# A change to a kernel

A Trainium2 kernel in raw Bass. Each change is traced through the code before it is run; then its result is given, and at the end why.

## The inputs

From the reference program:

~~~python
D_MODEL = 1024
BATCH = 1
SEQ = 512
DEPTH = 1
HEAD_DIM = 64
ATTN_SCALE = HEAD_DIM ** -0.5
SWA_Q_HEADS = 8
SWA_KV_HEADS = 2
SWA_GROUP = SWA_Q_HEADS // SWA_KV_HEADS
SWA_WINDOW = 128
SWA_BLOCK = 128
MOBA_HEADS = 8
MOBA_BLOCK = 256
MOBA_TOPK = 3
MOBA_Q_CHUNK = 32
NUM_BUCKETS = 32
MAX_EXACT = NUM_BUCKETS // 2
MAX_DISTANCE = 2048
N_ATTN_HEADS = SWA_Q_HEADS + MOBA_HEADS
SWA_Q_W = SWA_Q_HEADS * HEAD_DIM
SWA_KV_W = SWA_KV_HEADS * HEAD_DIM
MOBA_W = MOBA_HEADS * HEAD_DIM
N_BRANCHES = 2
IN_WIDTHS = (SWA_Q_W, SWA_KV_W, SWA_KV_W, MOBA_W, MOBA_W, MOBA_W, D_MODEL, D_MODEL)
IN_TOTAL = SWA_Q_W + 2 * SWA_KV_W + 3 * MOBA_W + N_BRANCHES * D_MODEL
D_FF = 4 * D_MODEL
N_MOD = 6
RMS_EPS = 1e-6
DEPTH_2 = 2
N_EVEN = (DEPTH_2 + 1) // 2
N_ODD = DEPTH_2 // 2
MIX_W = D_MODEL
A_WIDTH = MIX_W // 2
A_GROUPS = 8
A_GDIM = A_WIDTH // A_GROUPS
CHUNK = 128
B_WIDTH = MIX_W // 2
B_HEADS = 8
B_HDIM = B_WIDTH // B_HEADS
QBLOCK = 128
C_HEADS = 4
C_V = MIX_W // C_HEADS
def setup_inputs(seed=0):
    out = dict(first_inputs(seed))
    for name, value in second_inputs(seed + 1).items():
        if name != "x":
            out[name + "_2"] = value
    return out
def setup_inputs(seed=0):
    import zlib
    import numpy as np
    out = dict(_drawn_inputs(seed))
    spreads = {}
    factors = {'norm1_g': 7.591,
     'norm2_g': 2.879,
     'attn_sinks': 64.0,
     'sg_ln_g_2': 4.029,
     'sg_ln_b_2': 8.0,
     'sb_q_norm_g_2': 6.675,
     'sb_k_norm_g_2': 6.704,
     'od_conv_b_2': 8.0,
     'od_i_b_2': 64.0,
     'od_out_norm_g_2': 3.662}
    for name, (base, spread) in spreads.items():
        noise = np.random.default_rng([zlib.crc32(name.encode()), seed]).standard_normal(out[name].shape)
        drawn = base * np.exp(spread * noise) if base else spread * noise
        out[name] = jnp.asarray(drawn.astype(out[name].dtype))
    for name, factor in factors.items():
        out[name] = (out[name] * factor).astype(out[name].dtype)
    return out
~~~

## The kernel

This version passes the check below. Parts that the changes do not touch are left out, as marked.

~~~python
import itertools
from contextlib import ExitStack
import numpy as np
import concourse.bass as bass
from concourse import mybir
P = 128
S = 512
KT = 8
F32 = mybir.dt.float32
F32R = mybir.dt.float32r
ALU = mybir.AluOpType
ACT = mybir.ActivationFunctionType
# ... lines 13 to 31 left out
def chunk_plan():
# ... lines 33 to 52 left out
    plan += [("eu", n) for n in range(4)]
# ... lines 54 to 104 left out
def build(nc, W, X, CV, PAR, CON, OH, LNG, LNB, SGB, SGW, RB, OUT):
    scr = nc.dram_tensor("bias_scratch", (16, 640), F32)
    with ExitStack() as ctx:
# ... lines 108 to 110 left out
        A, B = [[sb(f"R{b}{p}", [P, KT, S], F32R) for p in "hl"] for b in range(2)]
# ... lines 112 to 119 left out
        TMP = sb("TMP", [P, 4, S])
# ... lines 121 to 211 left out
        def tensor(e):
# ... lines 213 to 237 left out
            def vgemm_part(tag, c0, c, x, banks, after):
# ... lines 239 to 241 left out
                for tt, b in enumerate(banks):
                    if c == 0:
                        open_bank(b)
                    for kk in range(2):
# ... lines 246 to 254 left out
                        elif last:
# ... lines 256 to 285 left out
            def first_projections():
                gemm([(("qa", n), WIDE[n], ("qkv", n + 1)) for n in range(3)], A,
                     lambda k: ("h1_lo", k + 1) if k < 7 else ("h1_lo7", 1))
                gemm([(("qa", 3), 5, ("qkv", 4))], A)
# ... lines 290 to 294 left out
                gemm([(("ka", 0), 0, ("qkv", 5))], A)
                gemm([(("va", 0), 1, ("qkv", 6))], A)
                for c in range(4):
                    vgemm_part("vb", 0, c, A, (2, 3, 4, 5), ("tok", 0))
# ... lines 299 to 388 left out
            def gb(n):
                gemm([(("gb", n), n % 2 if n < 2 else WIDE[n % 4], ("gb", n + 1))], A)
            def attention():
                e.wait_ge(sem["d_con2"], 16)
                for n in range(NP + 1):
                    p = n - 1
                    if n < NP:
                        scores(n)
                        gemm([(SIDE[2 * n], 0, ("side", 2 * n + 1))], A)
# ... lines 398 to 405 left out
                    if n < NP:
                        gemm([(SIDE[2 * n + 1], 1, ("side", 2 * n + 2))], A)
# ... lines 408 to 413 left out
            def merge():
# ... lines 415 to 428 left out
                for n in range(0, 8):
                    if n == 0:
                        gemm([(("wo", j), WIDE[j], ("res_x", RES["wo"] + j + 1)) for j in range(2)], A, lambda k: ("br_lo", k + 1))
                    elif n > 1:
                        gemm([(("wo", n), WIDE[n % 4], ("res_x", RES["wo"] + n + 1))], A)
# ... lines 434 to 439 left out
            def mlp(tag, x, dst, ready, norm):
                mid = None if norm is None else lambda: sums(norm)
                for blk in range(4):
                    for n in range(8):
# ... lines 444 to 449 left out
                        elif i > 1:
# ... lines 451 to 568 left out
            def even():
# ... lines 570 to 581 left out
                for n in range(10):
# ... lines 583 to 585 left out
                    elif n < 8:
# ... lines 587 to 592 left out
                    elif n in (1, 3, 5):
# ... lines 594 to 597 left out
                        else:
                            gemm([(("eu", 0), 0, ("u_rr", 1))], B)
                        head_apply(c)
                    elif n in (2, 4):
                        gemm([even_job(n + 3, 1)], B)
                    elif n < 9:
                        gemm([(("eu", n - 5), (n - 5) % 2, ("u_rr", n - 4))], B)
# ... lines 605 to 610 left out
                gemm([(("ewo", j), WIDE[2 + j], ("res_x", RES["ewo"] + j + 1)) for j in range(2)], A,
                     lambda k: ("u_lo", k + 1) if k < 4 else ("o_lo", 8 + k - 3))
                for j in range(2, 8):
                    gemm([(("ewo", j), WIDE[(2 + j) % 4], ("res_x", RES["ewo"] + j + 1))], A)
# ... lines 615 to 657 left out
            def odd():
# ... lines 659 to 697 left out
                gemm([(("owo", j), WIDE[2 + j], ("res_x", RES["owo"] + j + 1)) for j in range(2)], A, lambda k: ("ol", k + 1),
                     lambda: ml_c(3), 3)
                for j in range(2, 8):
                    gemm([(("owo", j), WIDE[(2 + j) % 4], ("res_x", RES["owo"] + j + 1))], A)
# ... lines 702 to 706 left out
            mlp("m0", B, A, lambda k: ("h2_lop" if k % 2 else "h2_lo", k // 2 + 1), None)
            even()
            mlp("m1", B, A, lambda k: ("flo", FOLD["ewo"] + k + 1), 3)
            odd()
            mlp("m2", B, A, lambda k: ("flo", FOLD["owo"] + k + 1), 5)
        def scalar(e):
# ... lines 713 to 741 left out
            def start():
# ... lines 743 to 753 left out
                for k in range(KT):
# ... lines 755 to 761 left out
                    e.activation(A[0][:, k, :], TMP[:, k % 4, :], ACT.Copy).then_inc(sem["h1_hi"])
# ... lines 763 to 849 left out
            def merge():
                for n in range(8):
                    hi()
                    e.wait_ge(sem["mrg"], 3 * n + 3)
                    e.activation(A[0][:, n, :], TMP[:, 2 * n % 4, :], ACT.Copy).then_inc(sem["br_hi"])
# ... lines 855 to 858 left out
            def norm2():
                sqrt(NS[:, 1, 0:4], RS[1] + 1)
                for k in range(KT):
                    j = k % 4
                    e.wait_ge(sem["nrm1"], k + 1)
                    if k % 2 == 0:
                        e.activation(B[0][:, k, :], TMP[:, j, :], ACT.Identity,
                                     bias=mod_col(24 + k)).then_inc(sem["h2_hi"])
                    else:
                        e.activation(TMP[:, j, :], TMP[:, j, :], ACT.Identity,
                                     bias=mod_col(24 + k)).then_inc(sem["h2_sh"])
                        e.wait_ge(sem["h2_sh"], k // 2 + 1)
                        e.activation(B[0][:, k, :], TMP[:, j, :], ACT.Copy).then_inc(sem["h2_hi"])
            def mlp(tag, norm, then=None):
                base = MLP[tag]
                for blk in range(4):
                    for n in range(8):
                        i = 8 * blk + n
                        j, b = i % 4, WIDE[(16 * blk + n) % 4]
                        if norm is None:
                            e.wait_ge(sem["mm"], NO[tag + "i", i] + 1)
                            if i > 3:
                                e.wait_ge(sem["mlp_lo"], base + i - 3)
                            e.activation(TMP[:, j, :], ps(b), ACT.Relu).then_inc(sem["mlp_rr"])
                            e.wait_ge(sem["mlp_sq"], base + i + 1)
                            e.activation(A[0][:, n, :], TMP[:, j, :], ACT.Copy).then_inc(sem["mlp_hi"])
                            if i:
                                hi(2 if i == 1 else 1)
                        else:
                            if i == 0:
                                sqrt(NS[:, norm, 0:4], RS[norm] + 1)
                                hi(2)
                                bring(norm)
                            if i > 2:
                                hi()
                            e.wait_ge(sem["mlp_rr"], base + i + 1)
                            e.activation(TMP[:, j, :], TMP[:, j, :], ACT.Square).then_inc(sem["mlp_sq"])
                            e.wait_ge(sem["mlp_sq"], base + i + 1)
                            e.activation(A[0][:, n, :], TMP[:, j, :], ACT.Copy).then_inc(sem["mlp_hi"])
                    for n in range(8):
                        i = 8 * blk + n
                        if blk == 3 and then is not None:
                            if norm is None:
                                then(n)
                                hi()
                            else:
                                hi()
                                then(n)
                        else:
                            hi()
                if then is not None and norm is not None:
                    hi()
            def m0_then(k):
                fold(k, gs[:, k:k + 1], ("mlp_x", MLP["m0"] + 25 + k))
                if k == 0:
                    e.activation(SQ[:], XT[:, 0, :], ACT.Square).then_inc(sem["sq"])
                    e.activation(SQ2, XT[:, 0, :], ACT.Square, scale=pc("final", 0)).then_inc(sem["sqf"])
                    return
                j, j2 = (2 * k) % 4, (2 * k + 1) % 4
                if k > 2:
                    e.wait_ge(sem["ssq"], 14 + k - 2)
                e.activation(TMP[:, j, :], XT[:, k, :], ACT.Square).then_inc(sem["sq"])
                if k > 2:
                    e.wait_ge(sem["ssqf"], k - 2)
                e.activation(TMP[:, j2, :], XT[:, k, :], ACT.Square, scale=pc("final", k)).then_inc(sem["sqf"])
            def even_sq(m):
                e.wait_ge(sem["eqk"], m + 1)
                if m > 1:
                    e.wait_ge(sem["hss"], m - 1)
                e.activation(TMP[:, m % 2, :], QKE[m], ACT.Square).then_inc(sem["hsq"])
            def st_exp(h):
                e.wait_ge(sem["zd"], 3 * h + 3)
                e.activation(ZR[h % 4], ZR[h % 4], ACT.Exp).then_inc(sem["za"])
            def st_soft_exp(h):
                e.wait_ge(sem["nab"], h + 1)
                e.activation(SPR[h % 2], SPR[h % 2], ACT.Exp).then_inc(sem["sxp"])
            def st_soft_ln(h):
                e.wait_ge(sem["sxp"], h + 1)
                e.activation(SPR[h % 2], SPR[h % 2], ACT.Ln, bias=1.0).then_inc(sem["sln"])
            def eu(n):
# ... lines 939 to 944 stand in the diff
                sqrt(NS[:, 5, 0:4], RS[2] + 1)
                sqrt(NS[:, 6, 0:4], RS[2] + 6)
                hi(2)
                bring(2)
                even_sq(0)
                even_sq(1)
                hi()
                head_sqrt(0)
                hi(2)
                e.wait_ge(sem["rs"], RS[2] + 8)
                for tt in range(4):
                    if tt < 3:
                        e.wait_ge(sem["vmm"], 3 + tt + 1)
                    else:
                        e.wait_ge(sem["mm"], NO["evg", 3] + 1)
                    e.activation(VG[:, tt, :], ps((4, 5, 0, 1)[tt]), ACT.Gelu_apprx_tanh,
                                 scale=NS[:, 6, tt:tt + 1]).then_inc(sem["tok"])
                hi(2)
                for tt in range(4):
                    e.wait_ge(sem["ln"], 3 * tt + 3)
                    e.activation(st[:, tt, 9:10], st[:, tt, 8:9], ACT.Sqrt).then_inc(sem["lsq"])
                hi(2)
                for tt in range(4):
                    if tt < 3:
                        e.wait_ge(sem["vmm"], 6 + tt + 1)
                    else:
                        e.wait_ge(sem["mm"], NO["ev", 3] + 1)
                    e.activation(VE[:, tt, :], ps((4, 5, 0, 1)[tt]), ACT.Identity,
                                 scale=NS[:, 6, tt:tt + 1]).then_inc(sem["tok"])
                hi()
                for n in range(10):
# ... lines 976 to 986 stand in the diff
                        if n > 1:
                            st_exp(n - 2)
                        st_soft_exp(n)
# ... lines 990 to 996 stand in the diff
                    elif n < 5:
                        even_sq(n + 3)
                    elif n < 9:
                        eu(n - 5)
                    if n >= 3 and n % 2:
                        m = (n - 3) // 2
                        close(A[0][:, 4 + m, :], ("spv", m + 1))
                hi()
                for k in range(8):
                    fold(k, pc("mlp0", k), ("res_x", RES["ewo"] + k + 1))
                    square(3, k, ("res_x", RES["ewo"] + k + 1))
                    if k:
                        hi(2 if k == 1 else 1)
            def conv(o):
                n = OQK[o]
                e.wait_ge(sem["c_rr"], o + 1)
                e.activation(TMP[:, o % 4, :], CT[:, o % 2, 3:515], ACT.Identity, scale=pc("convw", 4 * n + 3),
                             bias=pc("convb", n)).then_inc(sem["cv0"])
            def silu(o):
                e.wait_ge(sem["cv"], 3 * o + 3)
                e.activation(QK[:, OQK[o], :], TMP[:, o % 4, :], ACT.Silu).then_inc(sem["silu"])
            def v_odd(half):
                for tt in range(4):
                    if tt < 3:
                        e.wait_ge(sem["vmm"], 9 + 3 * half + tt + 1)
                    else:
                        e.wait_ge(sem["mm"], NO["ov", 4 * half + 3] + 1)
                    e.activation(VO[:, tt, 512 * half:512 * half + 512], ps((1, 4, 5, 0)[tt]), ACT.Identity,
                                 scale=NS[:, 4, tt:tt + 1]).then_inc(sem["tok"])
            def ml_a(h):
                q, j = h % 2, 2 + h % 2
                e.wait_ge(sem["dm"], h + 1)
                if h > 1:
                    e.wait_ge(sem["dd"], h - 1)
                for i in range(4):
                    ac = acol[:, 4 * i + h:4 * i + h + 1]
                    e.activation(WR[:, q, OFF[i]:OFF[i] + 128], TMP[:, j, 128 * i:128 * i + 128], ACT.Exp,
                                 bias=ac).then_inc(sem["wx"])
                    if i < 3:
                        e.activation(WR[:, q, OFF[i] + 128:OFF[i] + WID[i]], NMB[:, h, 128 * (i + 1):512], ACT.Exp,
                                     bias=ac).then_inc(sem["wx"])
            def ml_b(h):
                q = h % 2
                for e_, b in ((0, 5), (1, 7)):
                    e.wait_ge(sem["nd"], 2 * h + e_ + 1)
                    if h > 1:
                        e.wait_ge(sem["mhn"], 4 * (h - 2) + 3)
                    e.activation(HTR[q][:, e_, :], ps(b), ACT.Copy).then_inc(sem["num"])
                    if h:
                        e.wait_ge(sem["mb2"], h)
                    e.activation(TMP[:, e_, :], ps(b), ACT.Square).then_inc(sem["msq"])
            def ml_c(h):
                for k in (2 * h, 2 * h + 1):
                    e.wait_ge(sem["mhn"], 2 * k + 2)
                    e.activation(A[0][:, k, :], TMP[:, 2 + k % 2, :], ACT.Copy).then_inc(sem["oh"])
            def og(n):
                hi()
                o = OG[:, n % 2, :]
                e.wait_ge(sem["og_rr"], n + 1)
                e.activation(o, o, ACT.Sigmoid).then_inc(sem["og"])
            def odd():
                sqrt(NS[:, 4, 0:4], RS[4] + 1)
                hi(2)
                bring(4)
                conv(0)
                for o in range(1, 8):
                    conv(o)
                    hi()
                    silu(o - 1)
                silu(7)
                hi()
                e.wait_ge(sem["gt"], 6)
                e.activation(t2r, t2r, ACT.Exp).then_inc(sem["gx"])
                e.wait_ge(sem["gx"], 1)
                e.activation(t2r, t2r, ACT.Ln, bias=1.0).then_inc(sem["gx"])
                hi(2)
                v_odd(0)
                hi(2)
                e.wait_ge(sem["gtr"], 1)
                e.wait_ge(sem["ac"], 1)
# ... lines 1077 to 1125 left out
        def vector(e):
# ... lines 1127 to 1160 left out
            def rest(dst, k, src, hi_done, done):
                e.wait_ge(sem[hi_done[0]], hi_done[1])
                e.tensor_tensor(dst[1][:, k, :], src, r32(dst[0][:, k, :]), ALU.subtract).then_inc(sem[done])
# ... lines 1164 to 1171 left out
            def start():
# ... lines 1173 to 1186 left out
                rest(A, 7, TMP[:, 3, :], ("h1_hi", 8), "h1_lo7")
# ... lines 1188 to 1265 left out
            def merge():
                for n in range(8):
# ... lines 1268 to 1278 left out
                    rest(A, n, TMP[:, j, :], ("br_hi", n + 1), "br_lo")
# ... lines 1280 to 1307 left out
            def mlp(tag, norm, then=None):
                base = MLP[tag]
                for blk in range(4):
                    for n in range(8):
                        i = 8 * blk + n
                        j, b = i % 4, WIDE[(16 * blk + n) % 4]
                        if norm is None:
                            e.wait_ge(sem["mlp_rr"], base + i + 1)
                            e.tensor_tensor(TMP[:, j, :], TMP[:, j, :], TMP[:, j, :], ALU.mult).then_inc(sem["mlp_sq"])
                            rest(A, n, TMP[:, j, :], ("mlp_hi", base + i + 1), "mlp_lo")
                            if i:
                                lo(2 if i == 1 else 1)
                        else:
# ... lines 1321 to 1329 left out
                            rest(A, n, TMP[:, j, :], ("mlp_hi", base + i + 1), "mlp_lo")
# ... lines 1331 to 1342 left out
                        if norm is None:
                            lo()
                if then is not None and norm is not None:
                    lo()
            def m0_then(k):
                fold(k, gs[:, k:k + 1], "m0")
                if k:
                    j, j2 = (2 * k) % 4, (2 * k + 1) % 4
                    e.wait_ge(sem["sq"], 16 + k + 1)
                    e.wait_ge(sem["ssq"], 14 + k - 1)
                    e.tensor_tensor(SQ[:], SQ[:], TMP[:, j, :], ALU.add).then_inc(sem["ssq"])
                    e.wait_ge(sem["sqf"], k + 1)
                    if k > 1:
                        e.wait_ge(sem["ssqf"], k - 1)
                    e.tensor_tensor(SQ2, SQ2, TMP[:, j2, :], ALU.add).then_inc(sem["ssqf"])
            def sums_both():
                na, nb, done = NS[:, 5, 0:4], NS[:, 6, 0:4], sem["rs"]
                e.wait_ge(sem["ss"], 4)
                e.tensor_scalar(na, PSB[6][:, 0:4], 1.0 / 1024, EPS, ALU.mult, ALU.add).then_inc(done)
                e.tensor_scalar(nb, PSB[6][:, 4:8], 1.0 / 1024, None, ALU.mult).then_inc(done)
                e.wait_ge(sem["sqrt"], 3)
                e.reciprocal(na, na).then_inc(done)
                e.wait_ge(done, RS[2] + 3)
                e.tensor_tensor(nb, nb, na, ALU.mult).then_inc(done)
                e.wait_ge(done, RS[2] + 4)
                e.tensor_tensor(nb, nb, na, ALU.mult).then_inc(done)
                e.wait_ge(done, RS[2] + 5)
                e.tensor_scalar(nb, nb, EPS, None, ALU.add).then_inc(done)
                e.wait_ge(sem["sqrt"], 4)
                e.reciprocal(nb, nb).then_inc(done)
                e.wait_ge(done, RS[2] + 7)
                e.tensor_tensor(nb, nb, na, ALU.mult).then_inc(done)
            def even_rr(m, b):
                e.wait_ge(sem["mm"], NO[TODO[m]] + 1)
                e.tensor_tensor(QKE[m], ps(b), SQ[:], ALU.mult).then_inc(sem["eqk"])
            def head_norm(c):
                for m in (2 * c, 2 * c + 1):
                    mul, add = (1.0, 64 * EPS) if m % 2 == 0 else (1.0 / 64, EPS)
                    e.wait_ge(sem["hss"], 2 * c + 2)
                    e.tensor_scalar(HN[:, 8 * m:8 * m + 8], PSB[2][:, 8 * m:8 * m + 8], mul, add, ALU.mult,
                                    ALU.add).then_inc(sem["hn"])
            def head_recip(c):
                h = HN[:, 16 * c:16 * c + 16]
                e.wait_ge(sem["hsqrt"], c + 1)
                e.reciprocal(h, h).then_inc(sem["hn"])
            def head_apply(c):
                for m, b in ((2 * c, 3), (2 * c + 1, 7)):
                    e.wait_ge(sem["hspr"], m + 1)
                    e.scalar_tensor_tensor(QKE[m], QKE[m], pc("qn" if m % 2 == 0 else "kn"), ps(b), ALU.mult,
                                           ALU.mult).then_inc(sem["qkn"])
            def scale_x(k):
                e.scalar_tensor_tensor(XT[:, k, :], XT[:, k, :], pc("final", k), ps(6), ALU.mult,
                                       ALU.mult).then_inc(sem["fx"])
            def st_z(h):
                Z, up = ZR[h % 4], h % 2
                if h > 3:
                    e.wait_ge(sem["spv"], h // 2 - 1)
                e.wait_ge(sem["sqk"], 6 * (h // 2) + 5 + up)
                e.tensor_tensor(blocks(Z[:, 0:512], 4), blocks(ps(2 + 2 * up), 4), bcast(cc("smask"), 4),
                                ALU.add).then_inc(sem["z"])
                e.tensor_copy(Z[:, 512:1024], ps(3 + 2 * up)).then_inc(sem["z"])
                e.tensor_copy(Z[:, 1024:1280], ps(7, 256 * up, 256 * up + 256)).then_inc(sem["z"])
            def st_nab(h):
                Z = ZR[h % 4]
                e.wait_ge(sem["z"], 3 * h + 3)
                if h > 1:
                    e.wait_ge(sem["suf"], 3 * (h - 2) + 3)
                else:
                    e.wait_ge(sem["mx"], 4)
                e.scalar_tensor_tensor(SPR[h % 2], Z, -1.0, Z, ALU.mult, ALU.min).then_inc(sem["nab"])
            def st_sp(h):
                e.wait_ge(sem["sln"], h + 1)
                e.scalar_tensor_tensor(SPR[h % 2], ZR[h % 4], 0.0, SPR[h % 2], ALU.max, ALU.add).then_inc(sem["sp"])
            def st_zd(h):
                Z = ZR[h % 4]
                for p, b in enumerate((2, 3, 7) if h % 2 else (4, 5, 6)):
                    c0, c1 = PIECES[p]
                    e.wait_ge(sem["suf"], 3 * h + p + 1)
                    e.tensor_tensor(Z[:, c0:c1], Z[:, c0:c1], ps(b, 0, c1 - c0), ALU.subtract).then_inc(sem["zd"])
            def eu(n):
# ... lines 1423 to 1431 stand in the diff
                e.wait_ge(sem["rb"], BRING[2])
                even_rr(0, 0)
                even_rr(1, 1)
                e.wait_ge(sem["d_ev"], 64)
                e.wait_ge(sem["d_con2"], 16)
                e.tensor_tensor(SW, SW, bcast(cc("tri"), 8), ALU.mult).then_inc(sem["sw"])
                lo()
                head_norm(0)
                head_recip(0)
                e.wait_ge(sem["spr"], 4)
                scale_x(0)
                lo()
                head_apply(0)
                scale_x(1)
                scale_x(2)
                lo()
                for tt in range(4):
                    e.wait_ge(sem["tok"], tt + 5)
                    e.bn_stats(st[:, tt, 0:6], VG[:, tt, :]).then_inc(sem["ln"])
                    e.wait_ge(sem["ln"], 3 * tt + 1)
                    e.bn_aggr(st[:, tt, 6:8], st[:, tt, 0:6]).then_inc(sem["ln"])
                    e.wait_ge(sem["ln"], 3 * tt + 2)
                    e.tensor_scalar(st[:, tt, 8:9], st[:, tt, 7:8], EPS, None, ALU.add).then_inc(sem["ln"])
                lo(2)
                for tt in range(4):
                    v, done = VG[:, tt, :], sem["ln2"]
                    e.wait_ge(sem["lsq"], tt + 1)
                    e.reciprocal(st[:, tt, 10:11], st[:, tt, 9:10]).then_inc(done)
                    e.wait_ge(done, 4 * tt + 1)
                    e.tensor_scalar(v, v, st[:, tt, 6:7], st[:, tt, 10:11], ALU.subtract, ALU.mult).then_inc(done)
                    e.wait_ge(done, 4 * tt + 2)
                    e.tensor_tensor(v, v, LG, ALU.mult).then_inc(done)
                    e.wait_ge(done, 4 * tt + 3)
                    e.tensor_tensor(v, v, LB, ALU.add).then_inc(done)
                lo(3)
                for gp in range(4):
                    e.wait_ge(sem["spg"], gp + 1)
# ... lines 1469 to 1477 stand in the diff
                        st_z(n + 1)
                        lo()
# ... lines 1480 to 1485 stand in the diff
                            st_zd(n - 2)
                        st_nab(n)
                        st_zd(n - 1)
                        if n < 6:
                            head_norm((n + 1) // 2)
# ... lines 1491 to 1506 stand in the diff
                lo()
                for k in range(8):
                    e.wait_ge(sem["mm"], NO["ewo", k] + 1)
                    add_x(k, WIDE[(2 + k) % 4], "res_x")
                    fold(k, pc("mlp0", k), "ewo")
                    ssq(3, k)
                    if k:
                        lo(2 if k == 1 else 1)
            def conv_in(o, b):
                e.wait_ge(sem["mm"], NO["oqk", OQK[o]] + 1)
                if o < 2:
                    e.wait_ge(sem["pad"], 2)
                else:
                    e.wait_ge(sem["cv"], 3 * (o - 2) + 3)
                e.tensor_tensor(CT[:, o % 2, 3:515], ps(b), SQ[:], ALU.mult).then_inc(sem["c_rr"])
            def taps(o):
                n, t = OQK[o], TMP[:, o % 4, :]
                e.wait_ge(sem["cv0"], o + 1)
                for d in range(3):
                    if d:
                        e.wait_ge(sem["cv"], 3 * o + d)
                    e.scalar_tensor_tensor(t, CT[:, o % 2, d:d + S], pc("convw", 4 * n + d), t, ALU.mult,
                                           ALU.add).then_inc(sem["cv"])
            def gates():
                cib, cfb, done = COLS["ib"][0], COLS["fb"][0], sem["gt"]
                e.tensor_scalar(li, li, par[0:4, cib:cib + 1], None, ALU.add).then_inc(done)
                e.wait_ge(done, 3)
                e.tensor_scalar(fx, fx, par[0:4, cfb:cfb + 1], None, ALU.add).then_inc(done)
                e.wait_ge(done, 5)
                e.scalar_tensor_tensor(t2r, fx, -1.0, fx, ALU.mult, ALU.min).then_inc(done)
                e.wait_ge(done, 6)
                e.tensor_scalar(fx, fx, -1.0, 0.0, ALU.mult, ALU.max).then_inc(done)
                e.wait_ge(done, 7)
                e.wait_ge(sem["gx"], 2)
                e.tensor_tensor(t2r, t2r, fx, ALU.add).then_inc(done)
                one = cc("ones")[0:4, :]
                e.wait_ge(done, 8)
                e.tensor_tensor_scan(fx, bass.AP(one.tensor, one.offset, [one.ap[0], [0, S]]), t2r, 0.0, ALU.mult,
                                     ALU.subtract).then_inc(done)
                e.wait_ge(done, 9)
                e.tensor_tensor(li, li, fx, ALU.subtract).then_inc(done)
                e.wait_ge(done, 10)
                e.tensor_tensor_scan(t2r, li, li, 0.0, ALU.max, ALU.max).then_inc(done)
                e.wait_ge(done, 11)
                e.scalar_tensor_tensor(fx, fx, -1.0, t2r, ALU.mult, ALU.subtract).then_inc(done)
                e.wait_ge(done, 12)
                e.tensor_scalar(t2r, t2r, -1.0, None, ALU.mult).then_inc(done)
            def ml_a(h):
                q, j = h % 2, 2 + h % 2
                e.wait_ge(sem["nm"], h + 1)
                e.tensor_tensor(blocks(TMP[:, j, :], 4), blocks(NMB[:, h, :], 4), bcast(cc("cmask"), 4),
                                ALU.add).then_inc(sem["dm"])
                for m, b in enumerate((2, 3, 6)):
                    c0, c1 = ((0, 512), (512, 896), (896, 1280))[m]
                    at = 64 if m == 2 else 0
                    e.wait_ge(sem["wx"], 7 * h + 7)
                    e.wait_ge(sem["mqk"], 3 * h + m + 1)
                    e.scalar_tensor_tensor(WR[:, q, c0:c1], ps(b, at, at + c1 - c0), 128.0 ** -0.5, WR[:, q, c0:c1],
                                           ALU.mult, ALU.mult).then_inc(sem["msw"])
            def ml_b(h):
                e.wait_ge(sem["msq"], 2 * h + 2)
                e.tensor_tensor(TMP[:, 0, :], TMP[:, 0, :], TMP[:, 1, :], ALU.add).then_inc(sem["mss"])
            def ml_b3(h):
                c, done = cs8[:, h % 2, :], sem["hd"]
                em = emc.rearrange("p (a b) -> p a b", b=4)[:, :, h]
                den, ssq_ = c[:, 0:8:2], c[:, 1:8:2]
                e.wait_ge(sem["mtr"], h + 1)
                if h > 1:
                    e.wait_ge(sem["mspr"], h - 1)
                e.tensor_copy(c[:, 0:8], PSB[4][:, 0:8]).then_inc(done)
                e.wait_ge(done, 9 * h + 1)
                e.scalar_tensor_tensor(c[:, 8:12], den, -1.0, den, ALU.mult, ALU.max).then_inc(done)
                e.wait_ge(done, 9 * h + 2)
                e.wait_ge(sem["em"], 1)
                e.tensor_tensor(c[:, 8:12], c[:, 8:12], em, ALU.max).then_inc(done)
                e.wait_ge(done, 9 * h + 3)
                e.reciprocal(c[:, 12:16], c[:, 8:12]).then_inc(done)
                e.wait_ge(done, 9 * h + 4)
                e.tensor_tensor(c[:, 16:20], ssq_, c[:, 12:16], ALU.mult).then_inc(done)
                e.wait_ge(done, 9 * h + 5)
# ... lines 1587 to 1593 left out
            def ml_c(h):
# ... lines 1595 to 1597 left out
                for e_ in range(2):
# ... lines 1599 to 1606 left out
                    rest(A, k, t, ("oh", k + 1), "ol")
# ... lines 1608 to 1667 left out
        def gpsimd(e):
# ... lines 1669 to 1671 left out
            def low(k):
                e.wait_ge(sem["h1_hi"], k + 1)
                e.tensor_tensor(A[1][:, k, :], TMP[:, k % 4, :], r32(A[0][:, k, :]), ALU.subtract).then_inc(sem["h1_lo"])
# ... lines 1675 to 1762 left out
def kernel(**inputs):
# ... lines 1764 to 1778 left out
    cols = {"qa": wqa, "ka": win[:, 512:640], "va": win[:, 640:768], "qb": win[:, 768:1280],
            "kb": win[:, 1280:1792], "ga": win[:, 2304:3328], "gb": win[:, 3328:4352], "br": wbr,
            "wo": v["w_out"][0], "m0i": v["w_mlp_in"][0], "m1i": v["mlp_w1_2"][0], "m2i": v["mlp_w1_2"][1],
            "eq": ev[:, 1024:1536], "ek": ev[:, 1536:2048], "eu": ev[:, 0:512], "ewo": v["ev_w_out_2"][0],
# ... lines 1783 to 1787 left out
    for i, (k, n) in enumerate(plan):
        if k == "ada":
            W[i] = ada[:, 128 * n:128 * n + 128].T
        elif k in cols:
            W[i] = std(cols[k][:, 128 * n:128 * n + 128])
        elif k in downs:
            blk, m = n // 8, n % 8
            W[i] = std(downs[k][1024 * blk:1024 * blk + 1024, 128 * m:128 * m + 128])
        elif k == "ov":
# ... lines 1797 to 1835 left out
~~~

## The check

Each version is built for the chip and then run in the instruction-level simulator with its race detector on. The run must end, and the outputs must be finite and agree with the reference within bounds. A version can fail by a data race, a semaphore race, a deadlock, NaN or inf, wrong values, a read of memory that it has not written, or a refusal by the build. The simulator fills memory that was never written with NaN and refuses most reads of bytes that still belong to an earlier tile.

## Change 1, to the kernel above

~~~diff
--- before.py
+++ after.py
@@ -939,6 +939,8 @@
                 j = 2 + n % 2
                 e.wait_ge(sem["u_rr"], n + 1)
                 e.activation(TMP[:, j, :], TMP[:, j, :], ACT.Gelu_apprx_tanh).then_inc(sem["u_g"])
+            def eu_hi(n):
+                j = 2 + n % 2
                 e.wait_ge(sem["um"], n + 1)
                 e.activation(A[0][:, n, :], TMP[:, j, :], ACT.Copy).then_inc(sem["u_hi"])
             def even():
@@ -976,11 +978,14 @@
                     if n == 8:
                         st_exp(6)
                         hi()
+                        eu_hi(2)
                         st_exp(7)
                     elif n % 2 == 0:
                         if n:
                             st_exp(n - 2)
                         hi()
+                        if n > 5:
+                            eu_hi(n - 6)
                         st_soft_exp(n)
                         st_soft_ln(n)
                     elif n < 9:
@@ -990,7 +995,11 @@
                         hi()
                         if n < 6:
                             head_sqrt((n + 1) // 2)
+                        elif n > 5:
+                            eu_hi(n - 6)
                         st_soft_ln(n)
+                    if n == 9:
+                        eu_hi(3)
                     if n == 0:
                         even_sq(2)
                         even_sq(3)
@@ -1423,9 +1432,12 @@
                 j = 2 + n % 2
                 e.wait_ge(sem["mm"], NO["eu", n] + 1)
                 e.tensor_tensor(TMP[:, j, :], ps(n % 2), SQ[:], ALU.mult).then_inc(sem["u_rr"])
+            def eu_mix(n):
+                j = 2 + n % 2
                 e.wait_ge(sem["u_g"], n + 1)
                 e.tensor_tensor(TMP[:, j, :], TMP[:, j, :], MX[:, n, :], ALU.mult).then_inc(sem["um"])
-                rest(A, n, TMP[:, j, :], ("u_hi", n + 1), "u_lo")
+            def eu_rest(n):
+                rest(A, n, TMP[:, 2 + n % 2, :], ("u_hi", n + 1), "u_lo")
             def even():
                 sums_both()
                 lo(2)
@@ -1469,9 +1481,12 @@
                     e.tensor_tensor(blocks(MX[:, gp, :], 4), blocks(ps(WIDE[(2 + gp) % 4]), 4), bcast(SBT[:, gp, :], 4),
                                     ALU.add).then_inc(sem["mx"])
                 for n in range(10):
+                    if n > 5:
+                        eu_mix(n - 6)
                     if n == 8:
                         st_zd(7)
                         lo()
+                        eu_rest(2)
                     elif n % 2 == 0:
                         st_z(n)
                         st_nab(n)
@@ -1480,6 +1495,8 @@
                         if n == 0:
                             for k in range(3, KT):
                                 scale_x(k)
+                        if n > 5:
+                            eu_rest(n - 6)
                         st_sp(n)
                     elif n < 9:
                         if n > 1:
@@ -1491,16 +1508,20 @@
                         lo()
                         if n < 6:
                             head_recip((n + 1) // 2)
+                        if n > 5:
+                            eu_rest(n - 6)
                         st_sp(n)
                     if n == 0:
                         even_rr(2, 0)
                         even_rr(3, 1)
                     elif n < 5:
                         even_rr(n + 3, (n + 3) % 2)
-                    elif n < 9:
-                        eu(n - 5)
                     if n in (1, 3, 5):
                         head_apply((n + 1) // 2)
+                    if 5 <= n < 9:
+                        eu(n - 5)
+                    if n == 9:
+                        eu_rest(3)
                     if n >= 3 and n % 2:
                         m = (n - 3) // 2
                         close(8 + m, A, 4 + m)
~~~

### Trace

1. The hunks, in order.
 - Scalar `eu(n)` splits. `eu` keeps the gelu on `TMP[:, 2+n%2]` (`u_rr` to `u_g`). `eu_hi(n)` waits `um` and copies to `A[0][:, n]` (`u_hi`).
 - Scalar loop: `eu_hi(2)` at n=8, `eu_hi(0)` at n=6, `eu_hi(1)` at n=7, `eu_hi(3)` at n=9.
 - Vector `eu` splits. `eu` reads `ps(n % 2)` and writes TMP (`u_rr`), `eu_mix` multiplies by MX (`um`), `eu_rest` writes `A[1][:, n]` (`u_lo`).
 - Vector loop: `eu_mix(n-6)` at the top for n=6..9, and `eu_rest` after `lo()` at 6, 7, 8 and late at 9. `eu(n-5)` moves behind `head_apply`.

2. Coverage. Scalar n=6 enters the even branch, where `if n > 5: eu_hi(n - 6)` gives 0. n=7 takes `elif n > 5` and gives 1. n=8 has `eu_hi(2)`, and n=9 has `eu_hi(3)`. Vector `eu_mix` gives 0,1,2,3 at 6,7,8,9, and `eu_rest` gives 0 (even branch), 1 (odd branch), 2, 3. `eu` gives 0..3 at 5..8 on both engines. Each of `u_rr`, `u_g`, `um`, `u_hi`, `u_lo` is incremented once per index in rising order, four times in all. The thresholds n+1 match, and each semaphore has one producing engine in the printed lines. No semaphore ambiguity arises.

3. Does `eu(2)` overwrite TMP[2] too early? At vector n=7 `eu(2)` writes TMP[:, 2]. The earlier users are gelu(0), mix(0), the scalar copy of `eu_hi(0)` and `eu_rest(0)`. `eu_rest(0)` ran at vector n=6 and waited `("u_hi", 1)`, so the scalar copy had finished reading. Its own read is followed on Vector by `eu(1)` (`u_rr` 2), and `eu_mix(1)` waits `u_g` 2, which Scalar gives only after `u_rr` 2, so that read is complete before `eu(2)`. `eu(3)` at n=8 writes TMP[:, 3]; `eu_rest(1)` at n=7 waited `u_hi` 2. At most two indices are live, in two different slots. Closed by the wait inside `rest` for the scalar copy, and by the `u_g` wait of the next `eu_mix` for Vector's own read.

4. Read-after-write on each value. The gelu waits `u_rr` n+1. The mix waits `u_g` n+1. The copy waits `um` n+1. The subtract waits `u_hi` n+1, which transitively covers the Vector engine's own mix write. The Trainium skill, in its Vector engine page, warns that adjacent same-engine writes and reads need a semaphore. Here the handshake through Scalar supplies one, so the data is complete at each stage.

5. Can the new waits form a cycle at n=5 and n=6? Vector n=5 runs `st_zd(3)`, `st_nab(5)`, `st_zd(4)`, `head_norm(3)`, `lo()`, `head_recip(3)`, `st_sp(5)`, `head_apply(3)`, then `eu(0)`.
 Tensor n=5 prints `gemm([(("eu", 0), 0, ("u_rr", 1))], B)` and then `head_apply(c)`. The tuple's `u_rr` 1 is taken as the release for the next user of bank 0, as `u_rr` 1 could not precede its own matmul. The next printed use of bank 0 is eu 2 at n=7. Tensor's `head_apply(3)` writes banks 3 and 7, by vector's `((2 * c, 3), (2 * c + 1, 7))`, so it does not need bank 0 emptied. Vector gets `hspr`, finishes `head_apply(3)`, then emits `u_rr` 1.
 Scalar n=5 reaches `eu(0)` after `st_soft_ln(5)` and emits `u_g` 1 before its `close`.
 Vector n=6 then passes `eu_mix(0)`, giving `um` 1. Scalar n=6 does `st_exp(4)` (`zd` 15, from vector n=5), `hi()`, `eu_hi(0)` (`um` 1), giving `u_hi` 1. Vector runs `st_z(6)`, `st_nab(6)`, `st_z(7)`, `lo()` before `eu_rest(0)`. Scalar `st_soft_exp(6)` needs `nab` 7, given before `eu_rest(0)`. Vector `st_sp(6)` needs `sln` 7, which scalar gives after `eu_hi(0)` without any later vector value. No cycle.

6. n=7. Vector `eu_mix(1)` needs `u_g` 2 from scalar's `eu(1)` at the end of n=6, which needs `u_rr` 2 from vector's end of n=6. Good. Vector then does `st_zd(5)`, `st_nab(7)`, `st_zd(6)`, `lo()`. Scalar does `st_exp(5)` on `zd` 18, `st_soft_exp(7)` on `nab` 8, `hi()`, `eu_hi(1)` on `um` 2, then `st_soft_ln(7)`. `eu_rest(1)` comes before `st_sp(7)`, and `u_hi` 2 is issued before `st_soft_ln(7)`. Orders agree. Both engines then take `eu(2)` before their `close`, so `u_rr` 3 and `u_g` 3 do not depend on `spv` 3.

7. n=8. Vector: `eu_mix(2)` on `u_g` 3, `st_zd(7)`, `lo()`, `eu_rest(2)`, `eu(3)`. Scalar: `st_exp(6)` on `zd` 21, already given at vector n=7, then `hi()`, `eu_hi(2)`, `st_exp(7)` on `zd` 24, `eu(3)`. `eu_hi(2)` needs only `um` 3. Closed.
 n=9. `eu_mix(3)` needs `u_g` 4 from scalar n=8, `eu_hi(3)` needs `um` 4, `eu_rest(3)` needs `u_hi` 4. Both sit before the m=3 `close`. No engine waits on the other's close first.

8. The weight-split calls. The number and order of `hi()` and `lo()` are unchanged, and their bodies are left out. Could `eu_mix(0)` hold back the `lo()` at n=6 that its own input needs? Formerly the whole of eu 0 finished in vector n=5, before that `lo()`. Its projection therefore needs no later split. The same reasoning covers eu 1, 2 and 3: their first Vector step still comes in the same iteration as before.

9. PSUM banks 0 and 1. `eu(n)` still reads the bank only after `mm`, and the reuse in `("u_rr", n - 4)` is released by that read. At n=5 the read is merely later. `even_rr(7, 1)` ran at n=4, so bank 1 is unaffected.

10. Who else uses TMP[2], TMP[3] or MX during the longer lifetime? `even_sq` uses `TMP[:, m % 2]` and ends at m=7. The printed stick-breaking code uses ZR and SPR. The bodies of both `close` helpers are left out; the printed calls pass A row 4+m and `spv`, and no TMP slot is named. MX is last written before the loop. A rows 0..3 do not meet rows 4..7. No printed conflict.

11. After the loop, could `square(3, k)` on Scalar hit TMP[3] before `eu_rest(3)` reads it? It waits `res_x`, whose `add_x` follows `mm` of ewo. That projection waits `("u_lo", k + 1)` up to 4, so the read is complete. The same semaphore hands A rows 0..3 to the projection.

12. New operands: none. Gelu, Copy, multiply and subtract keep their engines, dtypes and shapes. Only times move.

13. The riskiest access is the `eu(2)` write of TMP[:, 2] while index 0 could still be in flight. It closes by `eu_rest(0)`'s `("u_hi", n + 1)` wait one iteration earlier for the scalar copy, and by `eu_mix(1)`'s `u_g` 2 wait for `eu_rest(0)`'s own read. The handshakes advance in matching order on both engines through n=9. The remaining doubt is the hidden `close` helpers. The forecast is a pass.

Verdict before the run: it passes the check (chance of passing: 88 in 100).

### Result

The version passed the check. It also gave the right result on a Trainium2 chip.

## Why change 1 passed

A near version deadlocked:

~~~text
DeadlockException: Deadlock detected!
simulate(): machine quiescent with 31 timeline(s) still parked — deadlock:
  core 0 I-10243: parked on SemWait { wait: SyncWait { sync_type: semaphore, id: 170, ant_name: Some("za"), wait_mode: sem_ge_imm, wait_value: Some(8), wait_reg: None }, receive_overhead_ns: 12 }
  core 0 I-1948: parked on SemWait { wait: SyncWait { sync_type: semaphore, id: 169, ant_name: Some("zd"), wait_mode: sem_ge_imm, wait_value: Some(24), wait_reg: None }, receive_overhead_ns: 8 }
[cut]
~~~

From that version to this one (the hunks that bear on the fault; 4 others are left out):

~~~diff
--- before.py
+++ after.py
@@ -979,4 +979,5 @@
                         st_exp(6)
                         hi()
+                        eu_hi(2)
                         st_exp(7)
                     elif n % 2 == 0:
@@ -993,7 +996,9 @@
                         if n < 6:
                             head_sqrt((n + 1) // 2)
+                        elif n > 5:
+                            eu_hi(n - 6)
                         st_soft_ln(n)
-                    if n > 5:
-                        eu_hi(n - 6)
+                    if n == 9:
+                        eu_hi(3)
                     if n == 0:
                         even_sq(2)
@@ -1432,5 +1437,6 @@
                 e.wait_ge(sem["u_g"], n + 1)
                 e.tensor_tensor(TMP[:, j, :], TMP[:, j, :], MX[:, n, :], ALU.mult).then_inc(sem["um"])
-                rest(A, n, TMP[:, j, :], ("u_hi", n + 1), "u_lo")
+            def eu_rest(n):
+                rest(A, n, TMP[:, 2 + n % 2, :], ("u_hi", n + 1), "u_lo")
             def even():
                 sums_both()
@@ -1476,8 +1482,10 @@
                                     ALU.add).then_inc(sem["mx"])
                 for n in range(10):
+                    if n > 5:
+                        eu_mix(n - 6)
                     if n == 8:
-                        eu_mix(2)
                         st_zd(7)
                         lo()
+                        eu_rest(2)
                     elif n % 2 == 0:
                         st_z(n)
~~~

The tightest place is iteration n=8 on Scalar and Vector. Scalar's `st_exp(7)` waits `zd` 3*7+3 = 24, which only Vector's `st_zd(7)` completes.

In the near version `eu_mix(2)` stood before `st_zd(7)` and still held `rest(...)`, which waits `u_hi` 3. Scalar issued `eu_hi(2)` only after `st_exp(7)`. So Vector waited for `u_hi` 3, Scalar for `zd` 24, and neither moved. The message names I-1948 parked on `zd` 24. The `za` 8 waiter is likely the consumer of `st_exp(7)`. The Vector wait on `u_hi` is not among the printed lines (cut).

This version removes the cycle. `eu_mix(2)` waits only `u_g` 3, given by Scalar at n=7. `eu_rest(2)`, with the `u_hi` wait, follows `st_zd(7)` and `lo()`. `eu_hi(2)` precedes `st_exp(7)` and needs only `um` 3, already produced ahead of `st_zd(7)`. By the printed lines either move alone would open this cycle (not run).

The deciding rule comes from the code plus the message: an in-order queue must not place a wait ahead of the instruction on which the other engine's producer depends. TMP slot reuse stays safe, because before `eu(n + 2)` the `u_hi` wait of `eu_rest(n)` covers the scalar copy, and the `u_g` wait of `eu_mix(n + 1)`, given behind the `u_rr` of `eu(n + 1)`, covers `eu_rest(n)`'s own read. The chip run also gave the right result.

The trace in hindsight. The forecast was right. Step 7 decided it: at n=8 it sets `eu_mix(2)` on `u_g` 3, then `st_zd(7)`, and `eu_hi(2)` before `st_exp(7)` on `zd` 24. Its closing `eu_hi(2)` "needs only `um` 3" holds, though its final step ranked the TMP[2] reuse as riskier than this ordering.

Step 10 is false in one detail: "the printed calls pass A row 4+m and `spv`". Only Scalar's call names `spv`; Vector's is `close(8 + m, A, 4 + m)`.

Steps 8, 10 and 11 rested on left-out bodies of `hi`, `lo`, `close` and `square`, and step 5 on its reading of the job tuple. The pass settles the doubt about the `close` helpers for the checked run.

To carry over. When a cross-engine handshake is split and interleaved into another pipeline, walk both engines' queues in each special-cased iteration, here n=8, and check that no wait precedes the work that the other engine needs before it can give the awaited increment.
